# A change to a kernel

A Trainium2 kernel in Tile for eight cores. Each change is traced through the code before it is run; then its result is given, and at the end why.

## The inputs

From the reference program:

~~~python
D_MODEL = 1024
BATCH = 1
SEQ = 2048
DEPTH = 1
HEAD_DIM = 64
D_MIX = D_MODEL
D_CONV = D_MIX // 2
D_ATTN = D_MIX - D_CONV
N_HEADS = D_ATTN // HEAD_DIM
CONV_WIDTH = 3
DILATED_BRANCHES = ((128, 1), (512, 4), (2048, 16))
BLOCK = 128
D_FF = ((-(-8 * D_MODEL // 3) + 255) // 256) * 256
D_IN = 3 * D_CONV + 3 * D_ATTN
EPS = 1e-6
kernel_name = "hybrid_shortconv_dilated_swa_swiglu"
_drawn_inputs = setup_float32
def setup_float32(seed: int = 0) -> dict:
    key = jax.random.key(0)
    ks = jax.random.split(key, 13)
    f32 = jnp.float32
    def gain(k_, n):
        return 1.0 + 0.05 * jax.random.normal(k_, (DEPTH, n), f32)
    return {
        "x": jax.random.normal(ks[0], (BATCH, SEQ, D_MODEL), f32),
        "g_mix": gain(ks[1], D_MODEL),
        "w_in": jax.random.normal(ks[2], (DEPTH, D_MODEL, D_IN), f32) * D_MODEL ** -0.5,
        "conv_w": jax.random.normal(ks[3], (DEPTH, CONV_WIDTH, D_CONV), f32) * CONV_WIDTH ** -0.5,
        "g_q": gain(ks[4], HEAD_DIM),
        "g_k": gain(ks[5], HEAD_DIM),
        "g_conv_out": gain(ks[6], D_CONV),
        "g_attn_out": gain(ks[7], D_ATTN),
        "w_out": jax.random.normal(ks[8], (DEPTH, D_MIX, D_MODEL), f32) * D_MIX ** -0.5,
        "g_ffn": gain(ks[9], D_MODEL),
        "w_gate": jax.random.normal(ks[10], (DEPTH, D_MODEL, D_FF), f32) * D_MODEL ** -0.5,
        "w_up": jax.random.normal(ks[11], (DEPTH, D_MODEL, D_FF), f32) * D_MODEL ** -0.5,
        "w_down": jax.random.normal(ks[12], (DEPTH, D_FF, D_MODEL), f32) * D_FF ** -0.5,
    }
def setup_float32(seed=0):
    import zlib
    import numpy as np
    out = dict(_drawn_inputs(seed))
    spreads = {}
    factors = {}
    for name, (base, spread) in spreads.items():
        noise = np.random.default_rng([zlib.crc32(name.encode()), seed]).standard_normal(out[name].shape)
        drawn = base * np.exp(spread * noise) if base else spread * noise
        out[name] = __import__('jax').numpy.asarray(drawn.astype(out[name].dtype))
    for name, factor in factors.items():
        out[name] = (out[name] * factor).astype(out[name].dtype)
    return out
def setup_inputs():
    return {k: jnp.asarray(v).astype(jnp.bfloat16) for k, v in setup_float32(0).items()}
~~~

## The kernel

This version passes the check below.

~~~python
import concourse.bass as bass
from concourse import mybir
from concourse.masks import make_identity
BF = mybir.dt.bfloat16
F32 = mybir.dt.float32
AF = mybir.ActivationFunctionType
OP = mybir.AluOpType
AX = mybir.AxisListType
NEG = -1.0e30
BIG = 3.0e38
EPS = 1e-6
BOUND = 30.0
GROUPS = [list(range(8))]
def input_shard_spec():
    return {}
def kernel(tc, ins, outs):
    nc = tc.nc
    out = outs[0]
    x = ins["x"][0]
    w_in = ins["w_in"][0]
    w_out = ins["w_out"][0]
    w_gate = ins["w_gate"][0]
    w_up = ins["w_up"][0]
    w_down = ins["w_down"][0]
    act, dve, pool, pe, sp = nc.scalar, nc.vector, nc.gpsimd, nc.tensor, nc.sync
    pid = nc.partition_id()
    act.preload_act_table_set("natural_log_exp_and_others")
    with (
        tc.sbuf_pool(name="const", bufs=1) as cst,
        tc.sbuf_pool(name="big", bufs=1) as big,
        tc.sbuf_pool(name="work", bufs=2) as wk,
        tc.sbuf_pool(name="work4", bufs=4) as wk4,
        tc.psum_pool(name="ps", bufs=2) as ps,
        tc.psum_pool(name="po", bufs=1) as po,
        tc.tile_pool(name="dram", bufs=1, space=bass.MemoryType.DRAM) as dram,
    ):
        O_WIN = 0
        O_WG = 49152
        O_WO = 139264
        O_XO = 155648
        O_HT = 159744
        O_QK = 163872
        O_VX = 172064
        O_MX = 184352
        O_SQ = 8192
        O_E = 114688
        O_SD = 126976
        def edge(later, earlier, sync, why):
            cls = mybir.DependencyClass.Sync if sync else mybir.DependencyClass.NoSync
            tc.add_manual_dep(later.ins, earlier.ins.name,
                              mybir.DependencyInfo(cls, mybir.DependencyReason.DATA), reason=why)
        xo = big.tile([128, 2, 1024], BF, name="xo", offset=O_XO)
        gb_mix = big.tile([128, 1024], BF, name="gb_mix", offset=O_E)
        xh = big.tile([2, 1024], BF, name="xh", offset=O_E + 2048)
        sp.dma_start(out=xo[:, 0, :], in_=x[bass.ds(pid * 256, 128), :])
        sp.dma_start(out=gb_mix[:], in_=ins["g_mix"][0].partition_broadcast(128))
        sp.dma_start(out=xo[:, 1, :], in_=x[bass.ds(pid * 256 + 128, 128), :])
        act.dma_start(out=xh[:], in_=x[bass.ds((pid * 256 + 2046) % 2048, 2), :])
        win = {}
        w_in_v = w_in.rearrange("(k p) c -> p k c", p=128)
        def load_win(i, nm, c0):
            win[nm] = big.tile([128, 8, 512], BF, name="win_" + nm, offset=O_WIN + 8192 * i)
            return [
                sp.dma_start(out=win[nm][:, 4 * hf:4 * hf + 4, :], in_=w_in_v[:, 4 * hf:4 * hf + 4, c0:c0 + 512])
                for hf in range(2)
            ]
        for i, (nm, c0) in enumerate((("v", 2560), ("k", 2048), ("q", 1536))):
            load_win(i, nm, c0)
        eps_t = cst.tile([128, 1], F32, name="eps_t")
        pool.memset(eps_t[:], EPS)
        ident = cst.tile([128, 128], BF, name="ident")
        make_identity(nc, ident[:])
        ones_c = cst.tile([128, 1], BF, name="ones_c")
        pool.memset(ones_c[:], 1.0)
        one_f = cst.tile([1, 1], F32, name="one_f")
        pool.memset(one_f[:], 1.0)
        gall = cst.tile([28, 128], BF, name="gall")
        gqr = cst.tile([1, 2, 64], BF, name="gqr")
        pool.dma_start(out=gqr[:, 0, :], in_=ins["g_q"][:, :])
        pool.dma_start(out=gqr[:, 1, :], in_=ins["g_k"][:, :])
        pool.dma_start(out=gall[16:28, :], in_=ins["conv_w"][0].rearrange("j (k p) -> (j k) p", p=128))
        pool.dma_start(out=gall[0:8, :], in_=ins["g_ffn"][0].rearrange("(k p) -> k p", p=128))
        pool.dma_start(out=gall[8:12, :], in_=ins["g_conv_out"][0].rearrange("(k p) -> k p", p=128))
        pool.dma_start(out=gall[12:16, :], in_=ins["g_attn_out"][0].rearrange("(k p) -> k p", p=128))
        hm8 = cst.tile([2, 8], F32, name="hm8")
        pool.memset(hm8[:], 1.0)
        pool.memset(hm8[:, 0:1], 0.0)
        def sel(ap, step, chan, fill):
            pool.affine_select(
                out=ap, in_=ap, pattern=[[step, 128]], compare_op=OP.is_ge, fill=fill,
                base=0, channel_multiplier=chan,
            )
        mk = cst.tile([128, 2, 128], BF, name="mk")
        pool.memset(mk[:], BIG)
        sel(mk[:, 0, :], 1, -1, 0.0)
        sel(mk[:, 1, :], -1, 1, 0.0)
        qkT = big.tile([65, 2, 2048], BF, name="qkT", offset=O_QK)
        qT, kT = qkT[:, 0, :], qkT[:, 1, :]
        pool.memset(qkT[64:65, 0, :], 0.0)
        pool.memset(qkT[64:65, 1, :], 1.0)
        vx = [big.tile([128, 16, 128], BF, name=f"vx{b}", offset=O_VX + 4096 * b) for b in range(3)]
        for b in range(3):
            pool.memset(vx[b][:, :, 64:128], 1.0)
        mq = big.tile([128, 3, 512], BF, name="mq", offset=O_E + 6656)
        pool.memset(mq[:], 0.0)
        for c in range(2):
            sel(mq[:, 0, c * 256:c * 256 + 128], 1, -1, NEG)
            sel(mq[:, 0, c * 256 + 128:c * 256 + 256], -1, 1, NEG)
        pool.memset(mq[:, 1, 0:128], NEG)
        sel(mq[:, 1, 128:256], -1, 1, NEG)
        sel(mq[:, 1, 256:384], 1, -1, NEG)
        sel(mq[:, 1, 384:512], -1, 1, NEG)
        for c in range(4):
            sel(mq[:, 2, c * 128:c * 128 + 128], -1, 1, NEG)
        def ln_exp(dst, src, n):
            act.activation(out=dst, in_=src, func=AF.Ln, scale=1.0 / n, bias=eps_t[0:src.shape[0], :])
            act.activation(out=dst, in_=dst, func=AF.Exp, scale=-0.5)
        def rstd_of(src, n, nm):
            r = wk.tile([src.shape[0], src.shape[1]], F32, name=nm)
            ln_exp(r[:], src, n)
            return r
        hT = big.tile([128, 8, 258], BF, name="hT", offset=O_HT)
        ss = cst.tile([128, 3], F32, name="ss")
        xin = [xo[:, 0, :], xo[:, 1, :], xh[:]]
        hin = [wk.tile([128, 1024], BF, name="h"), wk.tile([128, 1024], BF, name="h"),
               cst.tile([2, 1024], BF, name="hh")]
        def in_stat(t):
            n = xin[t].shape[0]
            junk = wk.tile([128, 1024], BF, name="junk")
            act.activation(out=junk[0:n, :], in_=xin[t], func=AF.Square, accum_out=ss[0:n, t:t + 1])
            return rstd_of(ss[0:n, t:t + 1], 1024, "r0")
        def in_gain(t):
            dve.tensor_tensor(out=hin[t][:], in0=xin[t], in1=gb_mix[0:xin[t].shape[0], :], op=OP.mult)
        def in_scale(t, r):
            dve.tensor_scalar(out=hin[t][:], in0=hin[t][:], scalar1=r[:], scalar2=None, op0=OP.mult)
        def in_tr(t):
            n = xin[t].shape[0]
            tps = []
            for hf in range(2):
                tp = ps.tile([128, 4, 128], BF, name="b")
                for k in range(4):
                    pe.transpose(tp[:, k, 0:n], hin[t][:, hf * 512 + k * 128:hf * 512 + k * 128 + 128], ident[0:n, 0:n])
                tps.append(tp)
            return tps
        def in_evac(t, tps):
            n = xin[t].shape[0]
            c0 = 0 if t == 2 else 2 + t * 128
            for hf in range(2):
                (dve.tensor_copy if hf == 0 or t == 2 else act.copy)(
                    out=hT[:, 4 * hf:4 * hf + 4, c0:c0 + n], in_=tps[hf][:, :, 0:n])
        vs = big.tile([128, 2, 512], BF, name="vs", offset=O_E + 4096)
        qks = big.tile([64, 2, 2048], BF, name="qks", offset=O_SD)
        def proj(nm, t):
            z = ps.tile([128, 512], F32, name="a")
            for k in range(8):
                pe.matmul(z[:], lhsT=hT[:, k, 2 + t * 128:130 + t * 128], rhs=win[nm][:, k, :],
                          start=(k == 0), stop=(k == 7))
            return z
        def head_stat(z):
            sq = wk.tile([128, 512], F32, name="junk")
            act.activation(out=sq[:], in_=z[:], func=AF.Square)
            s8 = wk.tile([128, 8], F32, name="s8")
            dve.tensor_reduce(out=s8[:], in_=sq[:].rearrange("p (a c) -> p a c", a=8), axis=AX.X, op=OP.add)
            return s8
        def head_scale(z, s8):
            r8 = rstd_of(s8[:], 64, "r8")
            qk = wk4.tile([128, 8, 64], BF, name="p")
            dve.tensor_tensor(
                out=qk[:], in0=z[:].rearrange("p (a c) -> p a c", a=8),
                in1=r8[:].unsqueeze(2).to_broadcast([128, 8, 64]), op=OP.mult,
            )
            return qk
        def heads_out(qk, j, t, banks=None):
            dst = qks[:, j, :].rearrange("p (S f) -> p S f", S=8)[:, :, t * 128:t * 128 + 128]
            for hf in range(2):
                tp = (po if banks else ps).tile([64, 4, 128], BF, name=banks[hf] if banks else "b")
                for a in range(4):
                    pe.transpose(tp[:, a, :], qk[:, 4 * hf + a, :], ident[:])
                d = dst[:, 4 * hf:4 * hf + 4, :]
                if j == 0 and hf == 0:
                    act.activation(out=d, in_=tp[:], func=AF.Copy, scale=gqk[:])
                elif j == 0:
                    dve.tensor_scalar(out=d, in0=tp[:], scalar1=gqk[:], scalar2=None, op0=OP.mult)
                else:
                    (act.copy if hf == 0 else dve.tensor_copy)(out=d, in_=tp[:])
        order = tc.manual_schedule(engines={mybir.EngineType.PE, mybir.EngineType.DVE, mybir.EngineType.Activation, mybir.EngineType.Pool})
        order.__enter__()
        vd = dram.tile([2048, 64], BF, name="vd")
        v_cc = tc.collective(replica_groups=GROUPS, shared_outs=[vx[0][:], vd[:]], sems=1)
        ccv = v_cc.__enter__()
        warm = ps.tile([128, 512], F32, name="a")
        def keep_warm(n):
            for _ in range(n):
                pe.matmul(warm[:, 0:128], lhsT=ident[:], rhs=ident[:], start=True, stop=True)
        keep_warm(42)
        r = in_stat(0)
        in_gain(0)
        in_scale(0, r)
        in_gain(1)
        r = in_stat(1)
        in_scale(1, r)
        tps0 = in_tr(0)
        in_evac(0, tps0)
        keep_warm(12)
        tps1 = in_tr(1)
        in_evac(1, tps1)
        z = proj("v", 0)
        gqp = cst.tile([1, 64], F32, name="gqp")
        dve.scalar_tensor_tensor(out=gqp[:], in0=gqr[:, 0, :], scalar=0.125, in1=gqr[:, 1, :], op0=OP.mult, op1=OP.mult)
        gqm = cst.tile([1, 1], F32, name="gqm")
        dve.tensor_reduce(out=gqm[:], in_=gqp[:], axis=AX.X, op=OP.max, apply_absolute_value=True)
        flag = cst.tile([1, 1], mybir.dt.int32, name="flag")
        dve.tensor_scalar(out=flag[:], in0=gqm[:], scalar1=BOUND / 64.0, scalar2=None, op0=OP.is_gt)
        r = in_stat(2)
        in_gain(2)
        dve.tensor_tensor(out=r[:], in0=r[:], in1=hm8[:, bass.ds(pid, 1)], op=OP.mult)
        in_scale(2, r)
        act.copy(out=vs[:, 0, :], in_=z[:])
        z = proj("v", 1)
        gqt = ps.tile([64, 1], F32, name="b")
        pe.matmul(gqt[:], lhsT=gqp[:], rhs=one_f[:], start=True, stop=True)
        unsafe = nc.values_load(
            flag[:], engines=[mybir.EngineType.PE, mybir.EngineType.DVE, mybir.EngineType.SP],
            min_val=0, max_val=1, skip_runtime_bounds_check_because="flag is the 0/1 result of a comparison",
        )
        vlast = dve.tensor_copy(out=vs[:, 1, :], in_=z[:])
        gqk = cst.tile([64, 1], F32, name="gqk")
        dve.tensor_copy(out=gqk[:], in_=gqt[:])
        inc = ccv.remote_dma_broadcast_einops(
            vd[:].rearrange("(R t p) c -> p R t c", R=8, t=2), vs[:],
            remote_sem=ccv.sems[0], rearrange="R p t (S c) -> S p R t c",
        )
        inc += ccv.remote_dma_broadcast_einops(
            vx[0][:, :, 0:64], vs[:], remote_sem=ccv.sems[0], rearrange="R p t (S c) -> S p (R t) c",
        )
        ccv.wait_inc(ccv.sems[0], inc, acquire=[vx[0][:], vd[:]])
        v_cc.__exit__(None, None, None)
        for d in load_win(3, "u", 0):
            edge(d, vlast, True, "behind the exchange of v")
        sp.dma_start(out=vx[2][:, :, 0:64], in_=vd[:].rearrange("(i r) c -> i r c", r=16))
        for n in range(4):
            vxl = sp.dma_start(
                out=vx[1][:, 4 * n:4 * n + 4, 0:64],
                in_=vd[512 * n:512 * n + 512, :].rearrange("(i r) c -> i r c", r=4),
            )
        for d in load_win(4, "c", 1024):
            edge(d, vxl, False, "behind the reordered v")
        q_cc = tc.collective(replica_groups=GROUPS, shared_outs=[qkT[0:64, :, :]], sems=1)
        ccq = q_cc.__enter__()
        mixT = big.tile([128, 8, 256], BF, name="mixT", offset=O_MX)
        sqm = big.tile([128, 8, 256], BF, name="sqm", offset=O_SQ)
        us4 = big.tile([128, 4, 258], BF, name="us4", offset=O_E)
        yc4 = big.tile([128, 4, 256], F32, name="yc4", offset=O_E + 2080)
        def conv_mm(c, which):
            src = hT[:, :, 2:258] if which == "b" else hT[:]
            w = 256 if which == "b" else 258
            g = ps.tile([128, 512], F32, name="a")
            for k in range(8):
                pe.matmul(g[:, 0:w], lhsT=win[which][:, k, c * 128:c * 128 + 128], rhs=src[:, k, :], start=k == 0, stop=k == 7)
            return g
        def conv_post(c, which, g):
            if which == "u":
                act.copy(out=us4[:, c, :], in_=g[:, 0:258])
            elif which == "c":
                cu = wk.tile([128, 258], BF, name="cu")
                dve.tensor_tensor(out=cu[:], in0=g[:, 0:258], in1=us4[:, c, :], op=OP.mult)
                dve.tensor_scalar(out=yc4[:, c, :], in0=cu[:, 2:258], scalar1=cw(c, 2), scalar2=None, op0=OP.mult)
                return lambda: conv_taps(c, cu)
            else:
                mu = wk.tile([128, 256], BF, name="mu")
                dve.tensor_tensor(out=mu[:], in0=g[:, 0:256], in1=yc4[:, c, :], op=OP.mult)
                act.activation(out=mixT[:, c, :], in_=mu[:], func=AF.Copy, scale=gt[:, 8 + c:9 + c])
                pool.tensor_tensor(out=sqm[:, c, :], in0=mu[:], in1=mu[:], op=OP.mult)
        def conv_taps(c, cu):
            for j in (1, 0):
                dve.scalar_tensor_tensor(out=yc4[:, c, :], in0=cu[:, j:j + 256], scalar=cw(c, j), in1=yc4[:, c, :],
                                         op0=OP.mult, op1=OP.add)
        z0 = proj("k", 0)
        s0 = head_stat(z0)
        z1 = proj("k", 1)
        k0 = head_scale(z0, s0)
        s1 = head_stat(z1)
        z0 = proj("q", 0)
        heads_out(k0, 1, 0)
        k1 = head_scale(z1, s1)
        s0 = head_stat(z0)
        z1 = proj("q", 1)
        heads_out(k1, 1, 1, ("o0", "o1"))
        q0 = head_scale(z0, s0)
        s1 = head_stat(z1)
        tp = po.tile([128, 8, 2], BF, name="o2")
        for k in range(8):
            pe.transpose(tp[:, k, :], hin[2][:, k * 128:k * 128 + 128], ident[0:2, 0:2])
        dve.tensor_copy(out=hT[:, :, 0:2], in_=tp[:])
        heads_out(q0, 0, 0)
        q1 = head_scale(z1, s1)
        gtp = po.tile([128, 28], BF, name="o3")
        pe.transpose(gtp[:], gall[:], ident[0:28, 0:28])
        gt = cst.tile([128, 28], F32, name="gt")
        dve.tensor_copy(out=gt[:], in_=gtp[:])
        gffn = gt[:, 0:8]
        def cw(c, j):
            return gt[:, 16 + 4 * j + c:17 + 4 * j + c]
        g0 = conv_mm(0, "u")
        g1 = conv_mm(1, "u")
        heads_out(q1, 0, 1, ("o0", "o1"))
        inc = ccq.remote_dma_broadcast_einops(
            qkT[0:64, :, :].rearrange("p j (R f) -> p j R f", R=8), qks[:],
            remote_sem=ccq.sems[0], rearrange="R p j (S f) -> S p j R f",
        )
        ccq.wait_inc(ccq.sems[0], inc, acquire=[qkT[0:64, :, :]])
        q_cc.__exit__(None, None, None)
        for d in load_win(5, "b", 512):
            edge(d, ccq.triggers[-1], True, "behind the exchange of q, k")
        conv_post(0, "u", g0)
        conv_post(1, "u", g1)
        conv_post(2, "u", conv_mm(2, "u"))
        yT = big.tile([64, 8, 256], BF, name="yT", offset=O_SD)
        yR = big.tile([64, 8, 256], BF, name="yR", offset=O_SD + 4096)
        def qs(b, n, r, cnt=1):
            d = (1, 4, 16)[b]
            s0 = n * 128 * d + r
            return slice(s0, s0 + 128 * d * cnt - (d - 1), d)
        mx = [cst.tile([128, 16], F32, name=f"mx{b}") for b in range(3)]
        md = dram.tile([3, 2048], F32, name="md")
        mr = dram.tile([1, 2048], BF, name="mr")
        mm = cst.tile([128, 3, 16], F32, name="mm")
        m1 = cst.tile([128, 16], F32, name="m1")
        mn = cst.tile([128, 16], BF, name="mn")
        with tc.If(unsafe == 1, preferred_fallthrough_block=False):
            for b in range(2):
                for g in range(8):
                    s = ps.tile([128, 512], F32, name="b")
                    blks = [(2 * g, 0), (2 * g + 1, 0)] if b == 0 else [(g // 2, 2 * (g % 2)), (g // 2, 2 * (g % 2) + 1)]
                    firsts = [n == 0 for n, _ in blks]
                    if b == 0:
                        var = 1 if g == 0 else 0
                        pe.matmul(s[:], lhsT=ident[:], rhs=mq[:, var, :], start=True, stop=True)
                    elif g < 2:
                        pe.matmul(s[:, 0:256], lhsT=ident[:], rhs=mq[:, 1, 0:256], start=True, stop=True)
                        pe.matmul(s[:, 256:512], lhsT=ident[:], rhs=mq[:, 1, 0:256], start=False, stop=True, skip_group_check=True)
                    else:
                        pe.matmul(s[:], lhsT=ident[:], rhs=mq[:, 0, :], start=True, stop=True)
                    for i, (n, r) in enumerate(blks):
                        if firsts[i]:
                            pe.matmul(s[:, i * 256 + 128:i * 256 + 256], lhsT=qT[0:64, qs(b, n, r)],
                                      rhs=kT[0:64, qs(b, n, r)], start=False, stop=True, skip_group_check=True)
                        else:
                            pe.matmul(s[:, i * 256:i * 256 + 256], lhsT=qT[0:64, qs(b, n, r)],
                                      rhs=kT[0:64, qs(b, n - 1, r, 2)], start=False, stop=True, skip_group_check=True)
                    dve.tensor_reduce(out=mx[b][:, 2 * g:2 * g + 2], in_=s[:].rearrange("p (a c) -> p a c", a=2),
                                      axis=AX.X, op=OP.max)
            for g in range(4):
                s = ps.tile([128, 512], F32, name="b")
                pe.matmul(s[:], lhsT=ident[:], rhs=mq[:, 2, :], start=True, stop=True)
                for i in range(4):
                    pe.matmul(s[:, i * 128:i * 128 + 128], lhsT=qT[0:64, qs(2, 0, 4 * g + i)],
                              rhs=kT[0:64, qs(2, 0, 4 * g + i)], start=False, stop=True, skip_group_check=True)
                dve.tensor_reduce(out=mx[2][:, 4 * g:4 * g + 4], in_=s[:].rearrange("p (a c) -> p a c", a=4),
                                  axis=AX.X, op=OP.max)
            with nc.allow_non_contiguous_dma(reason="row maxima to token order"):
                sp.dma_start(out=md[0].rearrange("(n i) -> i n", i=128), in_=mx[0][:])
                sp.dma_start(out=md[1].rearrange("(n i r) -> i n r", i=128, r=4),
                             in_=mx[1][:].rearrange("p (n r) -> p n r", r=4))
                sp.dma_start(out=md[2].rearrange("(i r) -> i r", r=16), in_=mx[2][:])
            sp.dma_start(out=mm[:], in_=md[:].rearrange("b (j c) -> j b c", c=16))
            dve.tensor_tensor(out=m1[:], in0=mm[:, 0, :], in1=mm[:, 1, :], op=OP.max)
            dve.tensor_tensor(out=m1[:], in0=m1[:], in1=mm[:, 2, :], op=OP.max)
            dve.tensor_scalar(out=mn[:], in0=m1[:], scalar1=-1.0, scalar2=None, op0=OP.mult)
            sp.dma_start(out=mr[0].rearrange("(j c) -> j c", c=16), in_=mn[:])
            sp.dma_start(out=qkT[64:65, 0, :], in_=mr[:])
        conv_post(3, "u", conv_mm(3, "u"))
        conv_post(0, "c", conv_mm(0, "c"))()
        y_cc = tc.collective(replica_groups=GROUPS, shared_outs=[yR[:]], sems=1)
        ccy = y_cc.__enter__()
        o = [po.tile([128, 512], F32, name=f"o{c}") for c in range(4)]
        started = set()
        qk_mm = []
        def pv(vi, b, pieces, p):
            for c, sl, off, w in pieces:
                pe.matmul(o[c][:, sl], lhsT=vx[b][:, vi, :], rhs=p[:, off:off + w], start=c not in started,
                          stop=True, skip_group_check=True)
                started.add(c)
        def scores(b, blocks):
            s = ps.tile([128, 512], F32, name="b")
            p = wk4.tile([128, 512], BF, name="p")
            off = 0
            for i, (vi, ks, qsl, w) in enumerate(blocks):
                qk_mm.append(pe.matmul(s[:, off:off + w], lhsT=kT[:, ks], rhs=qT[:, qsl], start=(i == 0), stop=True,
                                       skip_group_check=True))
                off += w
            act.activation(out=p[:, 0:off], in_=s[:, 0:off], func=AF.Exp)
            nf = sum(1 for _, _, _, w in blocks if w == 256)
            nh = len(blocks) - nf
            if nf:
                pm = p[:, 0:256 * nf].rearrange("p (a h c) -> p a h c", a=nf, h=2)
                dve.tensor_tensor(out=pm, in0=pm, in1=mk[:].unsqueeze(1).to_broadcast([128, nf, 2, 128]), op=OP.min)
            if nh:
                pm = p[:, 256 * nf:off].rearrange("p (a c) -> p a c", a=nh)
                dve.tensor_tensor(out=pm, in0=pm, in1=mk[:, 0:1, :].to_broadcast([128, nh, 128]), op=OP.min)
            return p
        def values(b, blocks, p):
            off = 0
            for vi, _, _, w in blocks:
                if b == 0:
                    c, e = vi // 4, (vi % 4) * 128
                    if w == 256 and e == 384:
                        pieces = [(c, slice(384, 512), off, 128), (c + 1, slice(0, 128), off + 128, 128)]
                    else:
                        pieces = [(c, slice(e, e + w), off, w)]
                elif b == 1:
                    n, r = vi // 4, vi % 4
                    pieces = [(n + i, slice(r, 512, 4), off + 128 * i, 128) for i in range(w // 128)]
                else:
                    pieces = [(c, slice(vi, 512, 16), off + 32 * c, 32) for c in range(4)]
                pv(vi, b, pieces, p)
                off += w
        steps = []
        for g in range(4):
            steps.append((2, [(4 * g + i, qs(2, 0, 4 * g + i), qs(2, 0, 4 * g + i), 128) for i in range(4)]))
        for n in range(4):
            w, per_t = (256, 2) if n < 3 else (128, 4)
            for g in range(4 // per_t):
                steps.append((1, [(n * 4 + r, qs(1, n, r), qs(1, n, r, w // 128), w)
                                  for r in range(g * per_t, g * per_t + per_t)]))
        for g in range(8):
            blks = []
            for j in (2 * g, 2 * g + 1):
                w = 256 if j < 15 else 128
                blks.append((j, slice(128 * j, 128 * j + 128), slice(128 * j, 128 * j + w), w))
            steps.append((0, blks))
        wo = big.tile([128, 8, 1024], BF, name="wo", offset=O_WO)
        w_out_v = w_out.rearrange("(k p) c -> p k c", p=128)
        wg_v = w_gate.rearrange("(k p) c -> p k c", p=128)
        wu_v = w_up.rearrange("(k p) c -> p k c", p=128)
        wgu = []
        def load_piece(i, anchor):
            pair = []
            for j, (nm, v) in enumerate((("wg", wg_v), ("wu", wu_v))):
                w = big.tile([128, 8, 256], BF, name=f"{nm}{i}", offset=O_WG + 8192 * i + 4096 * j)
                edge(sp.dma_start(out=w[:], in_=v[:, :, i * 256:i * 256 + 256]), anchor, True, "paced")
                pair.append(w)
            wgu.extend((pair[0], pair[1], f) for f in range(2))
        N_EARLY_PIECES = 3
        def first_bulk():
            for qd in range(4):
                edge(sp.dma_start(out=wo[:, 2 * qd:2 * qd + 2, :], in_=w_out_v[:, 2 * qd:2 * qd + 2, :]),
                     qk_mm[0], True, "behind the exchange of q, k")
            for i in range(N_EARLY_PIECES):
                load_piece(i, qk_mm[0])
            for k in range(4, 8):
                pool.tensor_scalar(out=wo[:, k, :], in0=wo[:, k, :], scalar1=gt[:, 8 + k:9 + k], scalar2=None, op0=OP.mult)
        den = big.tile([64, 4, 512], F32, name="den", offset=O_WIN)
        def finish_act(c):
            act.activation(out=den[:, c, :], in_=o[c][64:128, :], func=AF.Ln)
            act.activation(out=den[:, c, :], in_=den[:, c, :], func=AF.Exp, scale=-1.0)
        def finish_dve(c):
            dve.tensor_tensor(
                out=yT[:, 2 * c:2 * c + 2, :].rearrange("p a b -> p (a b)"),
                in0=o[c][0:64, :], in1=den[:, c, :], op=OP.mult,
            )
        fill = {0: (1, "c"), 4: (2, "c"), 9: (3, "c"), 19: (0, "b"), 20: (1, "b"), 21: (2, "b")}
        LAG = 3
        ps_of = {}
        late = []
        def run_late():
            todo, late[:] = late[:], []
            for fn in todo:
                more = fn()
                if more:
                    late.append(more)
        for i in range(len(steps) + LAG):
            if i < len(steps):
                ps_of[i] = scores(*steps[i])
            if i == 0:
                first_bulk()
            run_late()
            if i in fill:
                g = conv_mm(*fill[i])
                late.append(lambda f=fill[i], g=g: conv_post(*f, g))
            if i >= LAG:
                j = i - LAG
                values(*steps[j], ps_of[j])
                if j >= 12 and j % 2 == 0:
                    finish_act((j - 12) // 2)
                    late.append(lambda c=(j - 12) // 2: finish_dve(c))
        g = conv_mm(3, "b")
        run_late()
        inc = ccy.remote_dma_broadcast_einops(
            yR[:], yT[:], remote_sem=ccy.sems[0], rearrange="R p S f -> S p R f"
        )
        ccy.wait_inc(ccy.sems[0], inc, acquire=[yR[:]])
        y_cc.__exit__(None, None, None)
        conv_post(3, "b", g)
        x1 = big.tile([128, 2, 1024], F32, name="x1", offset=O_VX)
        rms = cst.tile([128, 4], F32, name="rms")
        def half_mm(hb, t, P):
            ts = slice(t * 128, t * 128 + 128)
            for ks, c in (((0, 1, 2, 3), 0), ((0, 1, 2, 3), 1)) if hb else (((0, 1, 2), 0), ((0, 1, 2), 1), ((3,), 0), ((3,), 1)):
                    for k in ks:
                        pe.matmul(P[c][:], lhsT=mixT[:, hb * 4 + k, ts], rhs=wo[:, hb * 4 + k, c * 512:c * 512 + 512],
                                  start=k == 0, stop=k == 3)
                    if k == 3 and c == 0:
                        st = ps.tile([128, 512], F32, name="b")
                        for k in range(4):
                            pe.matmul(st[:, 0:1], lhsT=sqm[:, hb * 4 + k, ts], rhs=ones_c[:], start=(k == 0), stop=(k == 3))
            return st
        def half_rstd(hb, t, st):
            ln_exp(rms[:, 2 * hb + t:2 * hb + t + 1], st[:, 0:1], 512)
        def half_add(hb, t, c, P):
            cs = slice(c * 512, c * 512 + 512)
            dve.scalar_tensor_tensor(out=x1[:, t, cs], in0=P[c][:], scalar=rms[:, 2 * hb + t:2 * hb + t + 1],
                                     in1=xo[:, t, cs] if hb == 0 else x1[:, t, cs], op0=OP.mult, op1=OP.add)
        Pc = [ps.tile([128, 512], F32, name="a") for c in range(2)]
        st = half_mm(0, 0, Pc)
        half_rstd(0, 0, st)
        half_add(0, 0, 0, Pc)
        half_add(0, 0, 1, Pc)
        def y_copy(t):
            ts = slice(t * 128, t * 128 + 128)
            for b in range(2):
                d = dve.tensor_copy(out=mixT[64 * b:64 * b + 64, 4:8, ts], in_=yR[:, b::2, ts])
            return d
        ymix = y_copy(0)
        act.activation(out=sqm[0:64, 4:8, 0:128], in_=yR[:, 0::2, 0:128], func=AF.Square)
        act.activation(out=sqm[64:128, 4:8, 0:128], in_=yR[:, 1::2, 0:128], func=AF.Square)
        y_copy(1)
        dve.tensor_tensor(out=sqm[0:64, 4:8, 128:256], in0=yR[:, 0::2, 128:256], in1=yR[:, 0::2, 128:256], op=OP.mult)
        dve.tensor_tensor(out=sqm[64:128, 4:8, 128:256], in0=yR[:, 1::2, 128:256], in1=yR[:, 1::2, 128:256], op=OP.mult)
        for i in range(N_EARLY_PIECES, 11):
            load_piece(i, ymix)
        wd = big.tile([128, 22, 1024], BF, name="wd", offset=O_WIN)
        wd_v = w_down.rearrange("(k p) c -> p k c", p=128)
        for k in range(0, 22, 2):
            edge(sp.dma_start(out=wd[:, k:k + 2, :], in_=wd_v[:, k:k + 2, :]), ymix, True, "paced")
        h2T = big.tile([128, 8, 256], BF, name="h2T", offset=O_QK)
        ss2 = cst.tile([128, 4], F32, name="ss2")
        r2 = cst.tile([128, 2], F32, name="r2")
        h2 = [wk.tile([128, 1024], BF, name="h") for t in range(2)]
        def out_sq(t, c):
            cs = slice(c * 512, c * 512 + 512)
            junk = wk.tile([128, 512], BF, name="junk")
            act.activation(out=junk[:], in_=x1[:, t, cs], func=AF.Square, accum_out=ss2[:, 2 * t + c:2 * t + c + 1])
        def out_rstd(t):
            dve.tensor_tensor(out=ss2[:, 2 * t:2 * t + 1], in0=ss2[:, 2 * t:2 * t + 1], in1=ss2[:, 2 * t + 1:2 * t + 2], op=OP.add)
            ln_exp(r2[:, t:t + 1], ss2[:, 2 * t:2 * t + 1], 1024)
        def out_scale(t):
            dve.tensor_scalar(out=h2[t][:, 0:512], in0=x1[:, t, 0:512], scalar1=r2[:, t:t + 1], scalar2=None, op0=OP.mult)
            return act.activation(out=h2[t][:, 512:1024], in_=x1[:, t, 512:1024], func=AF.Copy, scale=r2[:, t:t + 1])
        def out_tr(t, hf):
            tp = ps.tile([128, 4, 128], BF, name="b")
            for i in range(4):
                pe.transpose(tp[:, i, :], h2[t][:, (4 * hf + i) * 128:(4 * hf + i) * 128 + 128], ident[:])
            return tp
        def out_evac(t, hf, tp):
            dve.tensor_tensor(out=h2T[:, 4 * hf:4 * hf + 4, t * 128:t * 128 + 128], in0=tp[:],
                              in1=gffn[:, 4 * hf:4 * hf + 4].unsqueeze(2).to_broadcast([128, 4, 128]), op=OP.mult)
        aT = big.tile([128, 22, 256], BF, name="aT", offset=O_WO)
        def gate_up_mm(f, t0, t1, gu):
            g_w, u_w, fi = wgu[f]
            fs = slice(fi * 128, fi * 128 + 128)
            for i, w in enumerate((g_w, u_w)):
                for k in range(8):
                    pe.matmul(gu[:, i, :], lhsT=w[:, k, fs], rhs=h2T[:, k, t0:t1],
                              start=k == 0, stop=k == 7, skip_group_check=True)
        def gate_up_act(f, t0, t1, gu):
            sg = wk.tile([128, 256], BF, name="sg")
            act.activation(out=sg[:, t0:t1], in_=gu[:, 0, :], func=AF.Silu)
            dve.tensor_tensor(out=aT[:, f, t0:t1], in0=gu[:, 1, :], in1=sg[:, t0:t1], op=OP.mult)
        PA = [po.tile([128, 512], F32, name=f"o{c}") for c in range(2)]
        PB = [po.tile([128, 512], F32, name=f"o{c + 2}") for c in range(2)]
        PC = [ps.tile([128, 512], F32, name="a") for c in range(2)]
        half_rstd(1, 0, half_mm(1, 0, PA))
        half_add(1, 0, 0, PA)
        out_sq(0, 0)
        half_add(1, 0, 1, PA)
        out_sq(0, 1)
        stB = half_mm(0, 1, PB)
        out_rstd(0)
        out_scale(0)
        half_rstd(0, 1, stB)
        stC = half_mm(1, 1, PC)
        half_rstd(1, 1, stC)
        half_add(0, 1, 0, PB)
        tp = out_tr(0, 0)
        tp2 = out_tr(0, 1)
        out_evac(0, 0, tp)
        out_evac(0, 1, tp2)
        half_add(0, 1, 1, PB)
        half_add(1, 1, 0, PC)
        out_sq(1, 0)
        half_add(1, 1, 1, PC)
        out_sq(1, 1)
        out_rstd(1)
        out_scale(1)
        act.preload_act_table_set("silu_and_others")
        EARLY = 6
        gus = []
        for f in range(0, EARLY, 2):
            gu = po.tile([128, 2, 2, 128], F32, name=f"o{f // 2}")
            if f == EARLY - 2:
                tp = out_tr(1, 0)
                tp2 = out_tr(1, 1)
                out_evac(1, 0, tp)
                out_evac(1, 1, tp2)
            for i in range(2):
                gate_up_mm(f + i, 0, 128, gu[:, i, :, :])
            gus.append(gu)
        for f in range(EARLY):
            gate_up_act(f, 0, 128, gus[f // 2][:, f % 2, :, :])
        for f in range(0, EARLY, 2):
            gu = ps.tile([128, 2, 2, 128], F32, name="a")
            for i in range(2):
                gate_up_mm(f + i, 128, 256, gu[:, i, :, :])
            for i in range(2):
                gate_up_act(f + i, 128, 256, gu[:, i, :, :])
        for f in range(EARLY, 22):
            gu = ps.tile([128, 2, 256], F32, name="a")
            gate_up_mm(f, 0, 256, gu)
            gate_up_act(f, 0, 256, gu)
        yo = big.tile([128, 2, 2, 512], BF, name="yo", offset=O_QK + 4096)
        out_v = out[0].rearrange("(r t p) (c d) -> t c p r d", r=8, t=2, c=2)
        for t in range(2):
            ts = slice(t * 128, t * 128 + 128)
            for c in range(2):
                cs = slice(c * 512, c * 512 + 512)
                dn = ps.tile([128, 512], F32, name="b")
                for k in range(22):
                    pe.matmul(dn[:], lhsT=aT[:, k, ts], rhs=wd[:, k, cs], start=k == 0, stop=k == 21)
                dve.tensor_tensor(out=yo[:, t, c, :], in0=dn[:], in1=x1[:, t, cs], op=OP.add)
                yG = big.tile([128, 8, 512], BF, name=f"yG{t}{c}", offset=O_WG + 8192 * (2 * t + c))
                with tc.collective(replica_groups=GROUPS, shared_outs=[yG[:]], sems=1) as cc:
                    (recv,) = cc.sems
                    inc = cc.remote_dma_broadcast_einops(yG[:], yo[:, t, c, :], remote_sem=recv, repeat="R p f -> S p R f")
                    cc.wait_inc(recv, inc, acquire=[yG[:]])
                sp.dma_start(out=out_v[t, c], in_=yG[:])
        order.__exit__(None, None, None)
~~~

## The check

Each version is built for the chip and then run in the instruction-level simulator with its race detector on. The run must end, and the outputs must be finite and agree with the reference within bounds. A version can fail by a data race, a semaphore race, a deadlock, NaN or inf, wrong values, a read of memory that it has not written, or a refusal by the build. The simulator fills memory that was never written with NaN and refuses most reads of bytes that still belong to an earlier tile. Tile gives a tile its slot at its first write; tiles of one tag take their slots in the order in which the code first writes them, while other ready work may be reordered; a deadlock over slots is found when the kernel is built.

## Change 1, to the kernel above

~~~diff
--- before.py
+++ after.py
@@ -1,5 +1,6 @@
 import concourse.bass as bass
 from concourse import mybir
+from concourse.libnrt import PhysicalAddress, get_dma_mask_from_physical, logical_to_physical_core_id
 from concourse.masks import make_identity
 BF = mybir.dt.bfloat16
 F32 = mybir.dt.float32
@@ -618,20 +619,33 @@
             gu = ps.tile([128, 2, 256], F32, name="a")
             gate_up_mm(f, 0, 256, gu)
             gate_up_act(f, 0, 256, gu)
-        yo = big.tile([128, 2, 2, 512], BF, name="yo", offset=O_QK + 4096)
-        out_v = out[0].rearrange("(r t p) (c d) -> t c p r d", r=8, t=2, c=2)
-        for t in range(2):
-            ts = slice(t * 128, t * 128 + 128)
-            for c in range(2):
-                cs = slice(c * 512, c * 512 + 512)
+        out_v = out[0].rearrange("(r t p) d -> t p r d", r=8, t=2)
+        parts = [(0, 0, 512), (0, 512, 512), (1, 0, 512), (1, 512, 256), (1, 768, 256)]
+        yG = [big.tile([128, 8, w], BF, name=f"yG{i}", offset=O_WG + (16384 * t + 16 * c0))
+              for i, (t, c0, w) in enumerate(parts)]
+        with tc.collective(replica_groups=GROUPS, shared_outs=[g[:, 1:8, :] for g in yG], sems=len(parts)) as cc:
+            for (t, c0, w), g in zip(parts, yG):
+                ts = slice(t * 128, t * 128 + 128)
                 dn = ps.tile([128, 512], F32, name="b")
                 for k in range(22):
-                    pe.matmul(dn[:], lhsT=aT[:, k, ts], rhs=wd[:, k, cs], start=k == 0, stop=k == 21)
-                dve.tensor_tensor(out=yo[:, t, c, :], in0=dn[:], in1=x1[:, t, cs], op=OP.add)
-                yG = big.tile([128, 8, 512], BF, name=f"yG{t}{c}", offset=O_WG + 8192 * (2 * t + c))
-                with tc.collective(replica_groups=GROUPS, shared_outs=[yG[:]], sems=1) as cc:
-                    (recv,) = cc.sems
-                    inc = cc.remote_dma_broadcast_einops(yG[:], yo[:, t, c, :], remote_sem=recv, repeat="R p f -> S p R f")
-                    cc.wait_inc(recv, inc, acquire=[yG[:]])
-                sp.dma_start(out=out_v[t, c], in_=yG[:])
+                    pe.matmul(dn[:, 0:w], lhsT=aT[:, k, ts], rhs=wd[:, k, c0:c0 + w], start=k == 0, stop=k == 21)
+                dve.tensor_tensor(out=g[:, 0, :], in0=dn[:, 0:w], in1=x1[:, t, c0:c0 + w], op=OP.add)
+            for arm in tc.SwitchCoreId([mybir.EngineType.Pool]):
+                rank = arm.logical % 8
+                node_of = [PhysicalAddress.from_phys(logical_to_physical_core_id(arm.logical - rank + r, arm.node_id_4))
+                           for r in range(8)]
+                if rank == 0:
+                    cc.wait_entry_barrier(synchronizes=[])
+                    inc = sum(get_dma_mask_from_physical(p.phys, arm.pa.phys).bit_count() for p in node_of[1:])
+                    for i, g in enumerate(yG):
+                        cc.wait_inc(cc.sems[i], inc, acquire=[g[:, 1:8, :]])
+                else:
+                    for i, g in enumerate(yG):
+                        cc.remote_dma(
+                            g[:, rank, :], g[:, 0, :], remote_sem=cc.sems[i],
+                            pid=node_of[0].pnc, routing_id=node_of[0].rid,
+                            dma_engine_mask=get_dma_mask_from_physical(arm.pa.phys, node_of[0].phys),
+                        )
+        for (t, c0, w), g in zip(parts, yG):
+            sp.dma_start(out=out_v[t, :, :, c0:c0 + w], in_=g[:])
         order.__exit__(None, None, None)
~~~

### Trace

1. The diff, hunk by hunk.
 - Import: adds `PhysicalAddress`, `get_dma_mask_from_physical` and `logical_to_physical_core_id`.
 - Removes `yo` at O_QK + 4096, four `yG{t}{c}` tiles and four broadcast collectives, each with its own `wait_inc`.
 - Adds `parts` (five pieces), a list of five `yG{i}` tiles in the O_WG area, and one collective with five semaphores whose shared outputs are `g[:, 1:8, :]`.
 - The down projection writes `dn[:, 0:w]` in tag "b", and the final add writes `g[:, 0, :]`.
 - Adds a per-core switch on Pool: rank 0 waits on `cc.sems[i]`, and ranks 1 to 7 send to core 0.
 - Five output DMAs follow the collective, after and outside the switch.

2. Offsets, in bytes per partition. `16384 * t + 16 * c0` gives 0, 8192, 16384, 24576 and 28672. Sizes are 8 * w * 2, so 8192, 8192, 8192, 4096 and 4096. The pieces end at 8192, 16384, 24576, 28672 and 32768. They neither overlap nor leave a gap. The factor 16 is 8 rows times 2 bytes, so it agrees with the sizes.

3. What lay there before? `load_piece(i)` puts wg{i} and wu{i} at O_WG + 8192 * i, so the new tiles cover pieces 0 to 3, which feed f = 0 to 7. `wd` spans O_WIN to 22 * 2048 = 45056, below 49152. `aT` starts at O_WO. Neither meets yG. The matmuls that read pieces 0 to 3 stand earlier in the code, and Tile orders a new tile behind the accesses of the old one. Locally this closes.

4. Can a peer write into core 0 while core 0 still runs gate and up? The tiles are declared in `shared_outs` on entry to the collective, and rank 0 has `cc.wait_entry_barrier(synchronizes=[])`. Ranks 1 to 7 issue `cc.remote_dma` inside the same collective, the place where the old broadcasts were issued. How the builder places the ready wait is not printed. No printed line shows the order broken, so no fault is established here.

5. Matmuls. Trip 0: part (0, 0, 512) uses ts 0:128 and wd columns 0:512, with 22 steps, `start` at k = 0 and `stop` at k = 21. Middle trip: part (1, 0, 512) uses ts 128:256. Last trip: (1, 768, 256) writes `dn[:, 0:256]` from wd columns 768:1024. Each output fits in a 2 KiB bank. Tag "b" has two slots, and each dn is read by one add before its slot is reused two trips later. The add has one PSUM input, `dn`, one SBUF input, `x1`, and a bf16 SBUF output at partition 0, all legal for VectorE. Slot use closes.

6. Values reaching core 0. Rank 3 writes its rows into its own `g[:, 0, :]` and sends them to `g[:, 3, :]` of node_of[0], which is logical core `arm.logical - rank`. Rank 0 keeps its own rows in slot 0. The output view `"(r t p) d -> t p r d"` has r = 8, t = 2 and p = 128, so r selects rows 256r. That matches `pid * 256` at the load. Core 0 therefore assembles a correct result.

7. Semaphores. Each part has its own semaphore, so increments of different parts cannot mix. The receiver sums the bit counts of `get_dma_mask_from_physical(p.phys, arm.pa.phys)` for seven peers. Sender k uses `(arm.pa.phys, node_of[0].phys)`, the same source and destination order. With one increment per engine in the mask, the two sides agree. The Trainium skill's DMA page says each participating engine's last descriptor adds one after its data, which fits this count. No early pass is visible, because the wait asks for the full total.

8. The source of a send is `g[:, 0, :]`, written on VectorE and read by a Pool-issued DMA. It is an access Tile sees. The later sp DMA only reads those bytes, so two reads do not conflict. Nothing afterwards reuses the area.

9. Who writes `g[:, 1:8, :]` on ranks 1 to 7? The sends all target node_of[0]. In the removed code `remote_dma_broadcast_einops(yG[:], yo[:, t, c, :], ...)` filled all eight rows on every core, and each core waited for them. In the new code the else arm has sends only: no receive, no `wait_inc`, no local copy and no memset. The add writes row 0 alone.

10. Do those cores read rows 1 to 7? The final loop is `sp.dma_start(out=out_v[t, :, :, c0:c0 + w], in_=g[:])`. It stands outside the `for arm` block and has no rank test, so it runs on all eight cores with all eight rows. On rank 5, part 0, it reads 128 partitions of 8 * 512 elements. Row 0 is new. Rows 1 to 7, that is bytes 1024 to 8191 from O_WG, were last written by the loads of wg0 and wu0, whose tiles are earlier ones. For part 4 they hold bytes of piece 3.

11. Might something else count as a write there? The `acquire=[g[:, 1:8, :]]` of `wait_inc` occurs only in the rank 0 arm. It may satisfy the builder's tracing, since all arms are traced, but on ranks 1 to 7 it never executes. Entry through `shared_outs` puts no data there. The stated rule refuses most reads of bytes that still belong to an earlier tile, and these are such bytes. Beyond that, row 0 on rank 5 would be stored as rank 0's rows, so that core's output would also be wrong if compared. Both matter only if the check runs and inspects cores other than core 0, and the printed lines name eight cores.

12. Weighing. Layout, matmuls, semaphore totals and the result on core 0 all close. The unguarded output DMA on ranks 1 to 7 reads seven rows that no one wrote on that core, and it does so on every schedule. It is met before any comparison of values. The forecast is a refused stale read. The remaining doubt is whether the shared-output declaration or the per-core check excuses the receiving rows on the other cores.

Verdict before the run: it reads memory that it has not written, or goes out of bounds (chance of passing: 39 in 100).

### Result

The version read memory that it had not written, or went out of bounds.

~~~text
concourse.bass_interp.WorkerFailure: Worker process crashed during simulation: 6 (exit code 1), 7 (exit code 1)
Worker 6 raised RuntimeError: Attempt to read data for sbuf tensor yG0_1806 (id: 166) accessed memory that's potentially conflicting with
- wg0_721 (line 441, id: 78)
- wu0_723 (line 441, id: 79)
~~~

## Trying a fix

Steps 9 to 11 found it: workers 6 and 7 read yG0_1806, whose rows 1 to 7 still belong to wg0_721 and wu0_723. The gather fills only core 0, so here the five stores are put on rank 0 alone; the other ranks have nothing complete to store.

~~~diff
--- before.py
+++ after.py
@@ -647,5 +647,7 @@
                             dma_engine_mask=get_dma_mask_from_physical(arm.pa.phys, node_of[0].phys),
                         )
-        for (t, c0, w), g in zip(parts, yG):
-            sp.dma_start(out=out_v[t, :, :, c0:c0 + w], in_=g[:])
+        for arm in tc.SwitchCoreId([mybir.EngineType.SP]):
+            if arm.logical % 8 == 0:
+                for (t, c0, w), g in zip(parts, yG):
+                    sp.dma_start(out=out_v[t, :, :, c0:c0 + w], in_=g[:])
         order.__exit__(None, None, None)
~~~

Only rank 0 now reads all eight rows, and its stores follow the join, so they wait for the largest announced count of each part. The other arms are empty, which the builder should accept. Two risks remain: the check may compare the output of every core, and then the unwritten copies fail; and a race in the gather may have been hidden by the crash. Chance of passing: 66 in 100.

The patched version passed the check.

The run confirms that five stores on rank 0 alone satisfy the check, and that empty arms are accepted; the patched version was not run on a chip. The patch cures the fault: the other ranks no longer read the rows that nobody sent them, and store no output. It keeps the gather to core 0 and gives up only the stores of ranks 1 to 7. Of the forecast's two risks, neither showed in the simulator.

## Why change 1 failed

The rule that decides comes from the check's text: most reads of bytes that still belong to an earlier tile are refused, and the output DMA's read is one of them. Before the change `cc.remote_dma_broadcast_einops(yG[:], yo[:, t, c, :], ...)` filled all eight rows on every core, and the `acquire=[yG[:]]` of that core's own wait held its output DMA until they had landed. On a chip the read would merely return old weights into rows that core 0's result does not use; core 0 is unaffected. Not run on a chip.

The trace in hindsight. The forecast was right, and steps 9 and 10 decided it. Their byte range and the tiles beneath it recount correctly.

Step 7's matching of the totals stands, but its "the wait asks for the full total", like step 1's "rank 0 waits", leaves out that `wait_inc` as called here executes nothing by itself; the output DMA, which reads the acquired rows, is what waits. Step 11's "on ranks 1 to 7 it never executes" misleads for the same reason: the call only declares a count, on rank 0 too. In the failing version the output DMA stands after the arms join, and the join pads the other arms up to the largest count, so on ranks 1 to 7 its wait is met although no data has come.

Step 10's "For part 4 they hold bytes of piece 3" holds: 28672 to 32767 is `wu3`.

Step 4 rested on the builder's unprinted ready wait; the patched version leaves it unfaulted in the simulator. Step 12's doubt is settled: `shared_outs` does not excuse the rows. Step 11's second point, that the other cores store their own row 0 as rank 0's rows, is gone from the patched version, where those cores store nothing; the check accepts that.

To carry over. When a broadcast becomes a gather to one core, check each read of the gathered tile that every core still executes: on the other cores the rows once received have no writer.
